# A change to a kernel

A Trainium2 kernel in raw Bass. Each change is traced through the code before it is run; then its result is given, and at the end why.

## The inputs

From the reference program:

~~~python
D_MODEL = 1024
BATCH = 1
SEQ = 512
DEPTH = 1
MIX_WIDTH = D_MODEL
HEAD_DIM = 64
N_HEADS = (MIX_WIDTH // 2) // HEAD_DIM
N_KV_HEADS = 2
ATTN_WIDTH = N_HEADS * HEAD_DIM
KV_WIDTH = N_KV_HEADS * HEAD_DIM
CONV_CH = MIX_WIDTH - ATTN_WIDTH
CONV_GROUPS = CONV_CH // HEAD_DIM
CONV_W = 31
IN_WIDTH = ATTN_WIDTH + 2 * KV_WIDTH + 2 * CONV_CH
Q_BLOCK = 128
GRID_W = 64
ROPE_THETA = 10000.0
ROPE_AXIS_DIM = HEAD_DIM // 2
N_KEYS = 128
N_EXPERTS = N_KEYS * N_KEYS
PEER_HEADS = 8
PEER_DQ = 256
PEER_TOPK = 16
TOKEN_CHUNK = 128
EPS = 1e-6
NORM_EPS = 1e-6
RWKV_HEAD = 64
RWKV_HEADS = D_MODEL // RWKV_HEAD
RWKV_DIM = RWKV_HEADS * RWKV_HEAD
DECAY_LORA = 64
ICLR_LORA = 64
GATE_LORA = 160
GN_EPS = 64e-5
RWKV_SPLIT = (RWKV_DIM, RWKV_DIM, RWKV_DIM, DECAY_LORA, ICLR_LORA, GATE_LORA)
RWKV_COLS = sum(RWKV_SPLIT)
NSA_HEAD = 64
NSA_HEADS = D_MODEL // NSA_HEAD
NSA_GROUPS = 4
NSA_HPG = NSA_HEADS // NSA_GROUPS
NSA_KV = NSA_GROUPS * NSA_HEAD
CMP_BLOCK = 32
SLC_BLOCK = 64
def setup_inputs(seed=0):
    out = dict(first_inputs(seed))
    for name, value in second_inputs(seed + 1).items():
        if name != "x":
            out[name + "_2"] = value
    return out
def setup_inputs(seed=0):
    import zlib
    import numpy as np
    out = dict(_drawn_inputs(seed))
    spreads = {}
    factors = {'q_norm_g': 7.224,
     'k_norm_g': 7.859,
     'conv_ln_b': 3.293,
     'rwkv_ln_b_2': 3.805,
     'cmp_pos_k_2': 8.0,
     'ffn_conv_b_2': 3.555}
    for name, (base, spread) in spreads.items():
        noise = np.random.default_rng([zlib.crc32(name.encode()), seed]).standard_normal(out[name].shape)
        drawn = base * np.exp(spread * noise) if base else spread * noise
        out[name] = __import__('jax').numpy.asarray(drawn.astype(out[name].dtype))
    for name, factor in factors.items():
        out[name] = (out[name] * factor).astype(out[name].dtype)
    return out
~~~

## The kernel

This version passes the check below. Parts that the changes do not touch are left out, as marked.

~~~python
import math
from contextlib import ExitStack
import numpy as np
import concourse.bass as bass
from concourse import mybir
F32 = mybir.dt.float32
BF16 = mybir.dt.bfloat16
U32 = mybir.dt.uint32
ALU = mybir.AluOpType
ACT = mybir.ActivationFunctionType
AX = mybir.AxisListType.X
P = 128
D = 1024
S = 512
NT = S // P
KD = D // P
EPS = 1e-6
HD = 64
NH, NKV = 8, 2
ATT = NH * HD
QKV = ATT + 2 * NKV * HD
CONV_CH = 512
KC = CONV_CH // P
TAPS = 31
PAD = (TAPS - 1) // 2
GRID_W = 64
ROPE_THETA = 10000.0
PH, TOPK, NKEYS = 8, 16, 128
# ... lines 29 to 66 left out
class Core:
    def __init__(self, nc, dram, ctx):
        self.nc, self.dram, self.ctx = nc, dram, ctx
        self.ps = ctx.enter_context(nc.psum_tensor("banks", [P, 8, 512], F32))
        self.sems = []
    def sb(self, name, shape, dt=F32):
        return self.ctx.enter_context(self.nc.sbuf_tensor(name, shape, dt))
    def sem(self, name):
        self.sems.append(self.nc.alloc_semaphore(name))
        return self.sems[-1]
# ... lines 77 to 83 left out
def load_constants(k):
# ... lines 85 to 90 left out
    loaded = k.sem("constants_loaded")
    with nc.Block() as block:
        @block.sync
        def _(sp):
            sp.dma_start(k.x[:], k.dram["x"].rearrange("(t p) d -> p t d", p=P)).then_inc(loaded, 16)
            sp.dma_start(k.cols[:], k.dram["cols"]).then_inc(loaded, 16)
            sp.dma_start(k.ident[:], k.dram["ident"]).then_inc(loaded, 16)
            sp.wait_ge(loaded, 48)
def normalize_to_columns(k, name, gain, keep=None):
    nc, ps = k.nc, k.ps
    with ExitStack() as stage:
        xn = stage.enter_context(nc.sbuf_tensor(f"{name}_scaled", [P, NT, D], F32))
        st = stage.enter_context(nc.sbuf_tensor(f"{name}_stats", [P, 4, NT], F32))
        squares = k.sem(f"{name}_squares")
# ... lines 105 to 112 left out
        with nc.Block() as block:
            if keep is not None:
                @block.sync
                def _(sp):
                    sp.dma_start(row[:], k.dram[gain].unsqueeze(0).to_broadcast([P, D])).then_inc(row_landed, 16)
            @block.scalar
            def _(act):
                for t in range(NT // 2):
                    act.activation(xn[:, t, :], k.x[:, t, :], ACT.Square, accum_out=st[:, 0, t:t + 1]).then_inc(squares, 1)
                act.wait_ge(stats, 1)
                act.activation(st[:, 2, :], st[:, 1, :], ACT.Sqrt).then_inc(root, 1)
                for d in range(KD):
                    act.wait_ge(turned, d + 1)
                    act.activation(k.xh[:, d, :], ps[:, d, :], ACT.Copy, scale=k.col(gain, d)).then_inc(hi_done, 1)
            @block.vector
            def _(dve):
                for t in range(NT // 2, NT):
                    dve.tensor_tensor_reduce(xn[:, t, :], k.x[:, t, :], k.x[:, t, :], 1.0, 0.0, ALU.mult, ALU.add,
                                             st[:, 0, t:t + 1]).then_inc(squares, 1)
                dve.wait_ge(squares, NT)
                dve.tensor_scalar(st[:, 1, :], st[:, 0, :], 1.0 / D, EPS, ALU.mult, ALU.add).then_inc(stats, 1)
                dve.wait_ge(root, 1)
                dve.reciprocal(st[:, 3, :], st[:, 2, :]).then_inc(stats, 1)
                dve.wait_ge(stats, 2)
                for t in range(NT):
                    dve.tensor_scalar(xn[:, t, :], k.x[:, t, :], st[:, 3, t:t + 1], None, ALU.mult).then_inc(scaled, 1)
# ... lines 139 to 147 left out
            def _(pe):
                for t in range(NT):
                    pe.wait_ge(scaled, t + 1)
                    for d in range(KD):
                        last = pe.transpose(ps[:, d, t * P:(t + 1) * P], xn[:, t, d * P:(d + 1) * P], k.ident[:])
                        if t == NT - 1:
                            last.then_inc(turned, 1)
class Chunks:
    def __init__(self, count, width, weights_stationary, source, take, ops=4):
        self.count, self.width, self.stationary = count, width, weights_stationary
        self.source = source
        self.take = take
        self.ops = ops
        self.helper = None
def stream_product(k, name, runs, kt=KD, acts=None, helper=None, helper_frees=False, helper_waits=None, takes=4,
# ... lines 163 to 170 left out
    with ExitStack() as stage:
# ... lines 172 to 187 left out
        def each(eng, body, first=0):
# ... lines 189 to 192 left out
        with nc.Block() as block:
            if zeroed is not None:
                @block.gpsimd
                def _(pool):
                    tensors, done = zeroed
                    for t in tensors:
                        ins = pool.memset(t, 0.0)
                    ins.then_inc(done, 1)
            @block.sync
            def _(sp):
                def load(c, slot, turn, r, local):
                    if at(c, 2):
                        sp.wait_ge(lo_done, c + (QS - 2))
                    for a, src in r.source(local):
                        sp.dma_start(raw[:, slot, :, a:a + src.shape[-1]], src).then_inc(landed[slot], 16)
                for q, rows in enumerate(quarters):
                    for a, src in runs[0].source(0):
                        sp.dma_start(raw[:, 0, rows, a:a + src.shape[-1]], src[:, rows]).then_inc(first_landed[q], 16)
# ... lines 211 to 219 left out
            def _(act):
                def high(c, slot, turn, r, local):
                    if isinstance(c, int) and c == 0:
                        for q, rows in enumerate(quarters):
                            act.wait_ge(first_landed[q], 16 * pieces[0])
                            act.copy(wh[:, 0, rows, 0:r.width], raw[:, 0, rows, 0:r.width]).then_inc(hi_done, 1)
# ... lines 226 to 229 left out
                    act.copy(wh[:, slot, :, 0:r.width], raw[:, slot, :, 0:r.width]).then_inc(hi_done, 1)
                def help_chunk(c, slot, r, local):
                    for j in range(r.ops):
# ... lines 233 to 235 left out
                        assist = r.helper or helper
                        assist(act, local, j, ps[:, 4 * slot + j, :]).then_inc(helped, 1)
                if helper is None:
                    for c in range(min(2, total)):
                        r, s = [(r, s) for r, s in zip(runs, starts) if s <= c][-1]
# ... lines 241 to 243 left out
                high(0, 0, 0, runs[0], 0)
                def step(c, slot, turn, r, local):
                    high(c, slot, turn, r, local)
                    if isinstance(local, int) and local == 0:
                        before = runs[runs.index(r) - 1]
                        help_chunk(c - 1, 1 - slot, before, before.count - 1)
                    else:
                        help_chunk(c - 1, 1 - slot, r, local - 1)
                r, s = [(r, s) for r, s in zip(runs, starts) if s <= 1][-1]
                step(1, 1, 0, r, 1 - s)
                each(act, step, 2)
                help_chunk(total - 1, (total - 1) % 2, runs[-1], runs[-1].count - 1)
            @block.vector
            def _(dve):
# ... lines 258 to 267 left out
                def take_chunk(c, slot, r, local):
                    for j in range(r.ops):
                        if helper is not None:
# ... lines 271 to 276 left out
                low(0, 0, runs[0])
                for r, s in zip(runs, starts):
# ... lines 279 to 281 left out
                    if s > 0:
                        before = runs[runs.index(r) - 1]
                        low(s, s % 2, r)
                        take_chunk(s - 1, (s - 1) % 2, before, before.count - 1)
                    pairs(dve, s + 1, s + r.count, step)
                take_chunk(total - 1, (total - 1) % 2, runs[-1], runs[-1].count - 1)
            @block.tensor
            def _(pe):
# ... lines 290 to 302 left out
                def product(c, slot, turn, r, local):
                    pe.wait_ge(lo_done, c + QS)
                    for j in range(r.ops):
                        if at(c, 2):
                            pe.wait_ge(helped if helper_frees else taken, 4 * c + (j - 7))
                        rows_of_bank(slot, r, j, slice(0, kt)).then_inc(ready, 1)
                for q, rows in enumerate(quarters):
                    pe.wait_ge(lo_done, q + 1)
                    for j in range(runs[0].ops):
                        m = rows_of_bank(0, runs[0], j, rows)
                        if q == QS - 1:
                            m.then_inc(ready, 1)
                if total > 1:
                    r, s = [(r, s) for r, s in zip(runs, starts) if s <= 1][-1]
                    product(1, 1, 0, r, 1 - s)
                each(pe, product, 2)
def weight_columns(w, first, width):
    view = w.rearrange("(k p) n -> p k n", p=P)
# ... lines 321 to 337 stand in the diff
        rowsum = sb("att_rowsum", [P, NT, NH])
        inv = sb("att_inv", [P, NT, NH])
        prob = sb("att_prob", [P, 2, S])
        probTh = sb("att_prob_t_hi", [P, 2, NT, P], BF16)
        probTl = sb("att_prob_t_lo", [P, 2, NT, P], BF16)
# ... lines 343 to 362 stand in the diff
        maxed = k.sem("att_maxed")
        expd = k.sem("att_exp")
        p_turned = k.sem("att_p_turned")
        p_kept = k.sem("att_p_kept")
        p_low = k.sem("att_p_low")
# ... lines 368 to 373 left out
        conv_last_done = k.sem("conv_last_tile_taps_done")
# ... lines 375 to 377 left out
        conv_turned = k.sem("conv_turned")
        conv_root = k.sem("conv_root")
        conv_scaled = k.sem("conv_scaled")
        conv_back = k.sem("conv_back")
        conv_act = k.sem("conv_act")
# ... lines 383 to 396 stand in the diff
                    w = k.cols[:, CONV_AT + j * TAPS + i:CONV_AT + j * TAPS + i + 1]
                    if i == 0:
                        pool.tensor_scalar(cv[:, j, :], hp[:, j, 0:S], w, k.col("conv_b", j), ALU.mult, ALU.add
                                           ).then_inc(conv_last_done, 1)
                        continue
                    if i >= 3:
                        pool.wait_ge(conv_last_done, i - 1)
                    pool.tensor_scalar(tap_in[:, i % 2, :], hp[:, j, i:i + S], w, None, ALU.mult).then_inc(tap_ready, 1)
                    pool.wait_ge(tap_ready, i)
                    pool.wait_ge(conv_last_done, i)
# ... lines 407 to 447 stand in the diff
                    w = k.cols[:, CONV_AT + j * TAPS + i:CONV_AT + j * TAPS + i + 1]
                    src = hp[:, j, i:i + S]
                    if i == 0:
                        ins = dve.tensor_scalar(cv[:, j, :], src, w, k.col("conv_b", j), ALU.mult, ALU.add)
                    else:
                        dve.wait_ge(conv_done, n - KC + 2)
                        ins = dve.scalar_tensor_tensor(cv[:, j, :], src, w, cv[:, j, :], ALU.mult, ALU.add)
                    ins.then_inc(conv_done, 1)
                def over_sums(t):
                    dve.wait_ge(summed, NH * (t + 1))
                    link(dve.reciprocal(inv[:, t, :], rowsum[:, t, :]))
                    dve.tensor_tensor(att[:, t, :].rearrange("p (h e) -> p h e", e=HD),
                                      ps[:, 6 + t % 2, :].rearrange("p (h e) -> p h e", e=HD),
                                      inv[:, t, :].unsqueeze(2).to_broadcast([P, NH, HD]), ALU.mult).then_inc(normed, 1)
# ... lines 462 to 468 left out
                dve.tensor_tensor(vl[:], qkv[:, :, NQK * HD:], vh[:], ALU.subtract).then_inc(v_low, 1)
                for u, (t, h) in enumerate(units):
                    dve.wait_ge(scored, u + 1)
                    dve.tensor_reduce(negmax[:, t, h:h + 1], ps[:, u % 2, :], AX, ALU.max, negate=True).then_inc(maxed, 1)
                    if u < TAPS:
                        for j in range(KC - 1):
                            tap(u * (KC - 1) + j)
# ... lines 476 to 489 left out
                link(dve.tensor_scalar(ln[:, 0, :], mv[:, :, 1], EPS, None, ALU.add))
                dve.wait_ge(conv_root, 1)
                link(dve.reciprocal(ln[:, 2, :], ln[:, 1, :]))
                for t in range(NT):
                    dve.tensor_scalar(cv[:, t, :], ps[:, 4 + t, :], mv[:, t, 0:1], ln[:, 2, t:t + 1],
                                      ALU.subtract, ALU.mult).then_inc(conv_scaled, 1)
                for c in range(KC):
                    dve.wait_ge(conv_act, 2 * c + 2)
# ... lines 498 to 507 stand in the diff
                for c in range(2):
                    act.copy(kT[:, c, :], ps[:, 4 + c, :]).then_inc(qk_kept, 1)
                def exponent(u):
                    t, h = units[u]
                    act.wait_ge(maxed, u + 1)
# ... lines 513 to 516 left out
                def keep(u):
# ... lines 518 to 520 left out
                    act.copy(probTh[:, u % 2], ps[:, 2 + u % 2, :].rearrange("p (s t) -> p s t", t=P)).then_inc(p_kept, 1)
                act.copy(vh[:], qkv[:, :, NQK * HD:]).then_inc(v_high, 1)
                exponent(0)
                for u in range(NU):
                    if u + 1 < NU:
                        exponent(u + 1)
                    keep(u)
# ... lines 528 to 534 stand in the diff
                    act.activation(silu[:, c, :], ps[:, c, :], ACT.Silu, bias=k.col("conv_ln_b", c),
                                   scale=k.col("conv_ln_g", c)).then_inc(conv_act, 1)
                    act.wait_ge(conv_act, 2 * c + 1)
                    act.copy(k.xh[:, 4 + c, :], silu[:, c, :]).then_inc(conv_act, 1)
            @block.tensor
            def _(pe):
                for t in range(NT):
                    pe.wait_ge(rotated, t + 1)
                    for c in range(6):
                        last = pe.transpose(ps[:, c, t * P:(t + 1) * P], rot[:, t, c * P:(c + 1) * P], k.ident[:])
# ... lines 545 to 586 left out
                pe.wait_ge(conv_done, (KC - 1) * TAPS)
                pe.wait_ge(conv_last_done, TAPS)
                for t in range(NT):
                    for c in range(KC):
# ... lines 591 to 593 left out
                for c in range(KC):
# ... lines 595 to 598 left out
DVE_LN_STEP = 4 + 4 * NT + NT + NT + 2
def pick_experts(k, pq, sel, rows):
    nc, ps = k.nc, k.ps
    NHH = 2 * PH
    with ExitStack() as stage:
        def sb(name, shape, dt=F32):
            return stage.enter_context(nc.sbuf_tensor(name, shape, dt))
# ... lines 606 to 616 left out
        half = sb("pair_halves", [P, 2, PH * TOPK], U32)
# ... lines 618 to 623 left out
        loaded = k.sem("pick_loaded")
        scored = k.sem("keys_scored")
        kept = k.sem("keys_kept")
        steps = k.sem("pick_steps")
# ... lines 628 to 644 left out
        with nc.Block() as block:
            @block.sync
            def _(sp):
                sp.dma_start(keys[:], k.dram["keys"].rearrange("h p n -> p h n")).then_inc(loaded, 16)
                sp.dma_start(iota16[:], k.dram["iota"][:, 0:TOPK]).then_inc(loaded, 16)
                def load(i):
                    if i >= 4:
                        sp.wait_ge(u_lo, i - 3)
                    sp.dma_start(u_raw[:, i % 4], k.dram["u"][GROUP * i + GROUP - 1:GROUP * (i + 1)].rearrange("i p c n -> p (i c) n")
                                 ).then_inc(u_landed[i % 4], 16)
# ... lines 655 to 664 left out
            def _(pool):
                for i in range(EARLY):
                    pool.wait_ge(u_hi, i + 1)
                    if i >= 2:
                        pool.wait_ge(h_ready, i - 1)
                    pool.tensor_tensor(ul[:, i % 2], u_raw[:, i % 4], uh[:, i % 2], ALU.subtract).then_inc(u_lo, 1)
            @block.tensor
            def _(pe):
                pe.wait_ge(loaded, 32)
# ... lines 674 to 707 left out
            def _(act):
# ... lines 709 to 716 left out
                def u_high(i):
# ... lines 718 to 722 left out
                    act.copy(uh[:, i % 2], u_raw[:, i % 4]).then_inc(u_hi, 1)
# ... lines 724 to 746 left out
            def _(dve):
                dve.wait_ge(loaded, 32)
# ... lines 749 to 758 left out
                count = [0]
                def link(ins):
                    count[0] += 1
                    ins.then_inc(steps, 1)
                    dve.wait_ge(steps, count[0])
# ... lines 764 to 806 left out
class ExpertRows:
    def __init__(self, k, ctx):
        def sb(name, shape, dt=F32):
            return ctx.enter_context(k.nc.sbuf_tensor(name, shape, dt))
        self.v_raw = sb("v_raw", [P, GROUP, D])
        self.ge_in = sb("gelu_early_rows", [P, 2, DT])
        self.first = sb("first_tile_normed", [P, D])
        self.index = sb("first_tile_rows", [P, 2, PH * TOPK], U32)
        self.gates = sb("first_tile_gates", [P, PH * TOPK])
        self.v_landed = [k.sem(f"v_landed{j}") for j in range(GROUP)]
        self.ge_landed = [k.sem(f"gelu_landed{s}") for s in range(2)]
# ... lines 818 to 823 left out
def spread_gates(k, sel, rows):
# ... lines 825 to 828 left out
    with ExitStack() as stage:
# ... lines 830 to 832 left out
        first = stage.enter_context(nc.sbuf_tensor("one_hot_first", [P, 2, NB // TI, NKEYS, TI], BF16))
        second = stage.enter_context(nc.sbuf_tensor("one_hot_second", [P, 2, NB // TI, NKEYS, TI], BF16))
# ... lines 835 to 837 left out
        loaded = k.sem("spread_loaded")
# ... lines 839 to 847 left out
        with nc.Block() as block:
            @block.sync
            def _(sp):
                sp.dma_start(iota[:], k.dram["iota"]).then_inc(loaded, 16)
# ... lines 852 to 902 left out
            def _(act):
                act.copy(sel16[:, 2], sel[:, 2]).then_inc(gate_hi, 1)
                act.copy(sel16[:, 0:2], sel[:, 0:2]).then_inc(halves, 1)
                act.wait_ge(loaded, 16)
                act.copy(iota_t[:], iota[:].unsqueeze(2).to_broadcast([P, NKEYS, TI])).then_inc(halves, 1)
# ... lines 908 to 925 left out
def run_experts(k, rows):
# ... lines 927 to 929 left out
    with ExitStack() as stage:
        def sb(name, shape, dt=F32):
            return stage.enter_context(nc.sbuf_tensor(name, shape, dt))
# ... lines 933 to 973 left out
        with nc.Block() as block:
# ... lines 975 to 998 left out
            def _(sp):
# ... lines 1000 to 1004 left out
                def load(g, slot, turn):
# ... lines 1006 to 1022 left out
            def _(act):
                def u_high(g, slot, turn, j):
                    act.wait_ge(u_landed[slot * LIVE + j], 16 * turn + 16)
                    act.copy(uh[:, j], u_raw[:, slot * LIVE + j]).then_inc(u_hi, 1)
                def v_high(g, j):
# ... lines 1028 to 1030 left out
                    act.copy(vh[:, j, :], v_raw[:, j, :]).then_inc(v_hi, 1)
                def group(g, slot, turn):
                    for j in range(GROUP):
# ... lines 1034 to 1049 left out
                        act.copy(wh[:, j, :], gh[:, j % 2, :]).then_inc(w_hi, 1)
# ... lines 1051 to 1061 left out
            def _(dve):
# ... lines 1063 to 1076 left out
                def group(g, slot, turn):
                    for j in range(GROUP):
# ... lines 1079 to 1087 left out
                        if j < LIVE:
                            dve.wait_ge(ge_done, LIVE * g + (j + 1))
                            src = ge[:, (slot + j) % 2, :]
                        else:
                            dve.wait_ge(ge_landed[slot], 16 * turn + 16)
                            src = ge_in[:, slot, :]
# ... lines 1094 to 1149 left out
def add_columns(k):
    nc, ps = k.nc, k.ps
    with ExitStack() as stage:
# ... lines 1153 to 1155 left out
        with nc.Block() as block:
            @block.scalar
            def _(act):
                for b in (0, 2, 4):
                    act.copy(flat[:, b * 512:(b + 1) * 512], ps[:, b, :]).then_inc(by_act, 1)
            @block.vector
            def _(dve):
                for b in (1, 3, 5):
                    dve.tensor_copy(flat[:, b * 512:(b + 1) * 512], ps[:, b, :]).then_inc(by_dve, 1)
                for n in range(2 * (NT - 1)):
                    h, t = divmod(n, NT - 1)
                    dve.wait_ge(turned, n + 1)
                    cols = slice(h * 512, (h + 1) * 512)
                    dve.tensor_tensor(k.x[:, t + 1, cols], ps[:, (6 + n) % 8, :], k.x[:, t + 1, cols], ALU.add).then_inc(added, 1)
            @block.tensor
            def _(pe):
                for n in range(2 * (NT - 1)):
                    h, t = divmod(n, NT - 1)
                    pe.wait_ge(by_act, (2, 3)[h])
                    pe.wait_ge(by_dve, (1, 3)[h])
                    for c in range(4):
                        last = pe.transpose(ps[:, (6 + n) % 8, c * P:(c + 1) * P],
                                            acc[:, 4 * h + c, t * P:(t + 1) * P], k.ident[:])
                    last.then_inc(turned, 1)
def scale_tokens(k, name, src, gain, residual):
    nc = k.nc
    with ExitStack() as stage:
        rows = stage.enter_context(nc.sbuf_tensor(f"{name}_gain", [P, D], F32))
        tmp = stage.enter_context(nc.sbuf_tensor(f"{name}_tmp", [P, NT, D], F32))
        st = stage.enter_context(nc.sbuf_tensor(f"{name}_st", [P, 4, NT], F32))
        loaded, squares, steps, root, scaled = [k.sem(f"{name}_{s}") for s in
                                                ("loaded", "squares", "steps", "root", "scaled")]
        with nc.Block() as block:
            @block.sync
            def _(sp):
                sp.dma_start(rows[:], k.dram[gain].unsqueeze(0).to_broadcast([P, D])).then_inc(loaded, 16)
            @block.scalar
            def _(act):
                for t in range(NT // 2):
                    act.activation(tmp[:, t, :], src[:, t, :], ACT.Square, accum_out=st[:, 0, t:t + 1]).then_inc(squares, 1)
                act.wait_ge(steps, 1)
                act.activation(st[:, 2, :], st[:, 1, :], ACT.Sqrt).then_inc(root, 1)
            @block.vector
            def _(dve):
                for t in range(NT // 2, NT):
                    dve.tensor_tensor_reduce(tmp[:, t, :], src[:, t, :], src[:, t, :], 1.0, 0.0, ALU.mult, ALU.add,
                                             st[:, 0, t:t + 1]).then_inc(squares, 1)
                dve.wait_ge(squares, NT)
                dve.tensor_scalar(st[:, 1, :], st[:, 0, :], 1.0 / D, EPS, ALU.mult, ALU.add).then_inc(steps, 1)
                dve.wait_ge(root, 1)
                dve.reciprocal(st[:, 3, :], st[:, 2, :]).then_inc(steps, 1)
                dve.wait_ge(steps, 2)
                dve.wait_ge(loaded, 16)
                for t in range(NT):
                    dst = tmp[:, t, :] if residual else k.x[:, t, :]
                    dve.scalar_tensor_tensor(dst, src[:, t, :], st[:, 3, t:t + 1], rows[:],
# ... lines 1212 to 1218 left out
                def _(pool):
                    for t in range(NT // 2):
                        pool.wait_ge(scaled, t + 1)
                        pool.tensor_tensor(k.x[:, t, :], tmp[:, t, :], k.x[:, t, :], ALU.add)
def block_one(k):
    nc = k.nc
    normalize_to_columns(k, "norm1", "norm1_g")
    with ExitStack() as stage:
# ... lines 1227 to 1239 stand in the diff
    stream_product(k, "w_out", [Chunks(2, 512, False, weight_columns(k.dram["w_out"], 0, 512), add_to_x)])
    experts = ExitStack()
    rows = ExpertRows(k, experts)
    normalize_to_columns(k, "norm2", "norm2_g", keep=rows.first[:])
    with ExitStack() as stage:
        sel = stage.enter_context(nc.sbuf_tensor("picked_columns", [P, 3, DT], F32))
        with ExitStack() as inner:
            pq = inner.enter_context(nc.sbuf_tensor("peer_queries", [P, 2 * PH, S], F32))
            stream_product(k, "peer_wq", [Chunks(4, 512, True, weight_columns(k.dram["peer_wq"], 0, 512),
                                                 lambda eng, c, j, bank: eng.tensor_copy(pq[:, 4 * c + j, :], bank)
                                                 if isinstance(c, int) else
                                                 eng.tensor_copy(pq[:, bass.ds(4 * c + j, 1), :], bank.unsqueeze(1)))])
# ... lines 1252 to 1261 left out
def rwkv_squash(k, z, tables):
    landed, squashed = k.sem("z_low_rank_landed"), k.sem("z_low_rank_squashed")
    with k.nc.Block() as block:
        @block.sync
        def _(sp):
            for n in range(RZ - 3 * KD):
                rows = min(P, RW_COLS - (3 * KD + n) * P)
                sp.dma_start(z[0:rows, n, :], k.dram["z"][3 * KD + n, 0:rows]).then_inc(landed, 16)
            tables.load(k, sp)
        @block.scalar
        def _(act):
            act.wait_ge(landed, 16 * (RZ - 3 * KD))
            act.activation(z[0:64, 0, :], z[0:64, 0, :], ACT.Tanh)
            act.activation(z[:, 1, :], z[:, 1, :], ACT.Sigmoid)
            act.activation(z[0:32, 2, :], z[0:32, 2, :], ACT.Sigmoid).then_inc(squashed, 1)
            act.wait_ge(squashed, 1)
def rwkv_names():
# ... lines 1279 to 1281 left out
    return {
# ... lines 1283 to 1300 left out
        "finish": {
            "vector": ["-", "-", "centred", "-", "variance", "-", "normed", "-", "-", "out", "out_lo"],
            "scalar": ["y", "squares", "gn_root", "out_hi"],
# ... lines 1304 to 1307 left out
class RwkvSteps:
    def __init__(self, eng, engine, sems):
        self.eng, self.engine, self.sems = eng, engine, sems
        self.tile, self.n = {}, {}
    def begin(self, part, j):
        self.tile[part], self.n[part] = j, 0
    def done(self, part, ins, name="-", hold=False):
# ... lines 1315 to 1318 left out
        if hold:
            self.eng.wait_ge(self.sems[part, self.engine], len(names) * self.tile[part] + self.n[part])
    def wait(self, part, engine, j, name, before=0):
        names = RW_NAMES[part][engine]
        self.eng.wait_ge(self.sems[part, engine], len(names) * j + (names.index(name) + 1 - before * len(names)))
# ... lines 1324 to 1330 left out
class RwkvTables:
    def __init__(self, k, ctx):
        def sb(name, shape, dt=F32):
            return ctx.enter_context(k.nc.sbuf_tensor(name, shape, dt))
        self.ones_h = sb("head_ones", [P, P])
        self.tri = sb("tri_masks", [P, 2, P], U32)
        self.dbl = sb("doubling_masks", [P, STAGES, 2, P // 2], U32)
        self.loaded = k.sem("rw_loaded")
    def load(self, k, sp):
        parts = [(self.ones_h[:], k.dram["head_ones"]), (self.tri[:], k.dram["tri_masks"]),
                 (self.dbl[:], k.dram["doubling_masks"])]
        for dst, src in parts:
            sp.dma_start(dst, src).then_inc(self.loaded, 16)
def rwkv_heads(k, low_z, oh, ol, tables, shared, nsa_out):
# ... lines 1345 to 1348 left out
    with ExitStack() as stage:
        def sb(name, shape, dt=F32):
            return stage.enter_context(nc.sbuf_tensor(name, shape, dt))
# ... lines 1352 to 1371 left out
        X = sb("inv", [P, 2, 2, NCH, P], BF16)
# ... lines 1373 to 1377 left out
        st = sb("state", [P, 2, HD])
# ... lines 1379 to 1395 left out
        loaded = tables.loaded
# ... lines 1397 to 1404 left out
        w_in = k.dram["w_in_2"].rearrange("(k p) n -> p k n", p=P)
# ... lines 1406 to 1414 left out
        with nc.Block() as block:
            @block.sync
            def _(sp):
                steps = RwkvSteps(sp, "sync", sems)
                def load_pair(j):
# ... lines 1420 to 1427 left out
                    for dst, src in ((w[0:64, 0, :], k.dram["rwkv_w2_2"][:, cols]), (w[64:P, 0, :], k.dram["rwkv_a2_2"][:, cols]),
                                     (w[:, 1, :], k.dram["rwkv_g2_2"][0:P, cols]), (w[0:32, 2, :], k.dram["rwkv_g2_2"][P:, cols])):
                        sp.dma_start(dst, src).then_inc(wj_landed[j % 2], 16)
                def load_gate(p):
                    if p >= 3:
                        sp.wait_ge(w_low, p - 2)
                    c, half = divmod(p, 2)
                    if p < 2 * KD:
                        src = w_in[:, :, first_gate + half * D + c * P:first_gate + half * D + (c + 1) * P]
                    else:
                        src = w_nsa[:, :, (p - 2 * KD) * P:(p - 2 * KD + 1) * P]
                    sp.dma_start(raw[:, p % 3], src).then_inc(w_landed[p % 3], 16)
# ... lines 1440 to 1473 left out
            def _(pool):
                pool.memset(ones[:], 1.0)
                pool.memset(fac2[:], 1.0)
                pool.memset(G2[0], 0.0).then_inc(cleared, 1)
                pool.wait_ge(spilled, 16)
                pool.memset(G2[1], 0.0).then_inc(cleared, 1)
                for p in range(3 * KD):
                    pool.wait_ge(w_high, p + 1)
                    pool.tensor_tensor(wl[:, p % 2], raw[:, p % 3], wh[:, p % 2], ALU.subtract).then_inc(w_low, 1)
            @block.vector
            def _(dve):
                steps = RwkvSteps(dve, "vector", sems)
                dve.wait_ge(loaded, 48)
                dve.wait_ge(cleared, 1)
                dve.memset(eye[:, 1], 0.0)
                dve.tensor_copy(eye[:, 0], k.ident[:].unsqueeze(1).to_broadcast([P, NCH, P])).then_inc(cleared, 1)
# ... lines 1490 to 2023 left out
def nsa_projection(k, q, ckv, ks, kw, v, gl):
# ... lines 2025 to 2038 left out
    def take_compressed(dve, c, j, bank):
        for g in range(2):
            dst = ckv[:, j // 2, 2 * (j % 2) + g, :]
# ... lines 2042 to 2072 left out
    ], zeroed=(empty, zeros))
def nsa_compress(k, ckv, kc, vblk):
    nc, ps = k.nc, k.ps
    with ExitStack() as stage:
        def sb(name, shape):
            return stage.enter_context(nc.sbuf_tensor(name, shape, F32))
# ... lines 2079 to 2087 left out
        loaded, cleared, summed, biased, hidden, spread, second = [
            k.sem(f"cmp_{s}") for s in ("loaded", "cleared", "summed", "biased", "hidden", "spread", "second")]
        with nc.Block() as block:
            @block.sync
            def _(sp):
                sp.dma_start(pos[:], k.dram["cmp_pos"]).then_inc(loaded, 16)
                for n, name in enumerate(("cmp_w1_k", "cmp_w1_v")):
                    sp.dma_start(w1[:, n], k.dram[name].rearrange("(j p) h -> p j h", p=P)).then_inc(landed[n], 16)
                for n, name in enumerate(("cmp_w2_k", "cmp_w2_v")):
                    for half in range(2):
                        sp.dma_start(w2[:, n, half, :], k.dram[name]).then_inc(loaded, 16)
            @block.gpsimd
            def _(pool):
                pool.memset(hid[:], 0.0)
                pool.memset(vblk[:], 0.0).then_inc(cleared, 1)
# ... lines 2103 to 2142 left out
            def _(act):
                act.wait_ge(cleared, 1)
                for n in range(2):
                    act.wait_ge(biased, n + 1)
                    act.activation(hid[:, n, :, 0:N_CMP], ps[:, n, 0:NSA_G * N_CMP].rearrange("p (g n) -> p g n", g=NSA_G),
                                   ACT.Gelu_apprx_tanh, bias=bias[:, n:n + 1]).then_inc(hidden, 1)
def nsa_compressed_attention(k, q, kc, vblk, gl, gates, ob):
    nc, ps = k.nc, k.ps
    H = NSA_HEADS
    with ExitStack() as stage:
        def sb(name, shape):
            return stage.enter_context(nc.sbuf_tensor(name, shape, F32))
# ... lines 2155 to 2157 left out
        st = sb("cmp_stats", [P, 4, H])
        pT = sb("cmp_prob_t", [P, 2, NSA_G, P])
        loaded, scored, steps, shifted, expd, weighted, turned, kept, out = [
            k.sem(f"cmpatt_{s}") for s in ("loaded", "scored", "steps", "shifted", "expd", "weighted", "turned", "kept", "out")]
        gated = k.sem("nsa_gates")
        summed = k.sem("cmpatt_summed")
        with nc.Block() as block:
            @block.sync
            def _(sp):
                sp.dma_start(tabs[:], k.dram["cmp_tables"]).then_inc(loaded, 16)
# ... lines 2168 to 2198 left out
            def _(dve):
                dve.wait_ge(loaded, 16)
                count = [0]
                def link(ins):
                    count[0] += 1
                    ins.then_inc(steps, 1)
                    dve.wait_ge(steps, count[0])
# ... lines 2206 to 2244 left out
def nsa_causal_and_rwkv_in(k, q, ks, kw, v, gates, ob):
    nc, ps = k.nc, k.ps
    H = NSA_HEADS
# ... lines 2248 to 2259 left out
    with ExitStack() as stage:
        def sb(name, shape, dt=F32):
            return stage.enter_context(nc.sbuf_tensor(name, shape, dt))
# ... lines 2263 to 2278 left out
        loaded, biased, scored, shifted, expd, turned, kept_high, kept_low, summed, steps, merged = [
            k.sem(f"nsa_{s}") for s in ("loaded", "biased", "scored", "shifted", "expd", "turned", "kept_high", "kept_low",
                                        "summed", "steps", "merged")]
# ... lines 2282 to 2285 left out
        w_in = k.dram["w_in_2"].rearrange("(k p) n -> p k n", p=P)
        def keys(t):
            return P * (t + 1)
        with nc.Block() as block:
            @block.sync
            def _(sp):
                def load(p):
                    if p >= 3:
                        sp.wait_ge(w_low, p - 2)
                    sp.dma_start(raw[:, p % 3, :, 0:width(p)], w_in[:, :, p * P:p * P + width(p)]).then_inc(landed[p % 3], 16)
# ... lines 2296 to 2436 left out
            def _(dve):
                count = [0]
                def link(ins):
                    count[0] += 1
                    ins.then_inc(steps, 1)
                    dve.wait_ge(steps, count[0])
# ... lines 2443 to 2472 left out
                def mix(p):
# ... lines 2474 to 2501 left out
        def _(sp):
            for n, part in enumerate((hi, lo)):
                sp.wait_ge((high, low)[n], KD)
                sp.dma_start(k.dram["nsa_parts"][:, n], part[:]).then_inc(stored, 16)
            sp.wait_ge(stored, 32)
        @block.tensor
        def _(pe):
            for d in range(KD):
                for t in range(NT):
                    last = pe.transpose(ps[:, d, t * P:(t + 1) * P], ob[:, t, d * P:(d + 1) * P], k.ident[:])
                last.then_inc(turned, 1)
        @block.scalar
        def _(act):
            for d in range(KD):
                act.wait_ge(turned, d + 1)
                act.copy(hi[:, d, :], ps[:, d, :]).then_inc(high, 1)
        @block.vector
        def _(dve):
            for d in range(KD):
                dve.wait_ge(high, d + 1)
                dve.tensor_tensor(lo[:, d, :], ps[:, d, :], hi[:, d, :], ALU.subtract).then_inc(low, 1)
def merge_branches(k, oa, mh, ml):
    nc = k.nc
    with ExitStack() as stage:
# ... lines 2526 to 2528 left out
        steps = k.sem("branch_steps")
        landed = [k.sem(f"branch_gates_landed{n}") for n in range(KD // 2)]
        count = [0]
# ... lines 2532 to 2537 left out
        def helper(act, c, j, bank):
# ... lines 2539 to 2544 left out
            def link(ins):
                count[0] += 1
                ins.then_inc(steps, 1)
                dve.wait_ge(steps, count[0])
# ... lines 2549 to 2557 left out
def feed_forward(k, ph, pl):
    nc = k.nc
    with ExitStack() as stage:
# ... lines 2561 to 2564 left out
        steps = k.sem("ffn_steps")
# ... lines 2566 to 2568 left out
            def _(dve):
                dve.memset(zin[:, :, 0:2], 0.0)
# ... lines 2571 to 2574 left out
        def helper(act, c, j, bank):
# ... lines 2576 to 2582 left out
        def take(dve, c, j, bank):
            tile = 2 * c + (j % 2 + KF * (j // 2))
            n = [(0, 2, 4, 9)[j]]
            def link(ins):
                n[0] += 1
                ins.then_inc(steps, 1)
                dve.wait_ge(steps, NSTEP * c + n[0])
# ... lines 2590 to 2601 left out
            dst = bass.ds(2 * c + (j - 2), 1)
# ... lines 2603 to 2606 left out
def block_two(k):
    nc = k.nc
    normalize_to_columns(k, "mix_pre", "norm_mix_pre_2")
    with ExitStack() as mixing:
        def sb(name, shape, dt=F32, stage=mixing):
            return stage.enter_context(nc.sbuf_tensor(name, shape, dt))
# ... lines 2613 to 2702 left out
def lay_out(inputs):
# ... lines 2704 to 2707 left out
    gains = np.concatenate([np.tile(f["q_norm_g"], NH), np.tile(f["k_norm_g"], NKV)])
# ... lines 2709 to 2722 left out
def shape_tables():
# ... lines 2724 to 2728 left out
    sin = np.concatenate([-np.sin(ang[0]), np.sin(ang[0]), -np.sin(ang[1]), np.sin(ang[1])], axis=1)
# ... lines 2730 to 2749 left out
        def _(sp):
            sp.dma_start(k.dram["out"].rearrange("(t p) d -> p t d", p=P), k.x[:]).then_inc(stored, 16)
            sp.wait_ge(stored, 16)
# ... lines 2753 to 2757 left out
    dram = {n: nc.dram_tensor(f"in_{n}", a.shape, mybir.dt.from_np(a.dtype), kind="ExternalInput").ap()
            for n, a in arrays.items()}
# ... lines 2760 to 2769 left out
~~~

## The check

Each version is built for the chip and then run in the instruction-level simulator with its race detector on. The run must end, and the outputs must be finite and agree with the reference within bounds. A version can fail by a data race, a semaphore race, a deadlock, NaN or inf, wrong values, a read of memory that it has not written, or a refusal by the build. The simulator fills memory that was never written with NaN and refuses most reads of bytes that still belong to an earlier tile.

## Change 1, to the kernel above

~~~diff
--- before.py
+++ after.py
@@ -321,17 +321,81 @@
     def source(local):
         return [(0, view[:, :, bass.ds(local * width + first, width)])]
     return source
-def mix_heads_and_conv(k, qkv, ag):
+NQK = NH + NKV
+class MixIn:
+    def __init__(self, k, ctx, qkv, ag):
+        def sb(name, shape):
+            return ctx.enter_context(k.nc.sbuf_tensor(name, shape, F32))
+        self.k, self.qkv, self.ag = k, qkv, ag
+        self.rope = sb("rope", [P, NT, 2 * HD])
+        self.gains = sb("qk_gains", [P, NQK * HD])
+        self.sq = sb("qk_squares", [P, NT, NQK * HD])
+        self.st = sb("qk_stats", [P, 4, NT, NQK])
+        self.rot = sb("qk_rotated", [P, NT, ATT + 4 * HD])
+        self.hp = sb("conv_in", [P, KC, S + 2 * PAD])
+        self.loaded = k.sem("mix_loaded")
+        self.steps = k.sem("mix_dve_steps")
+        self.qk_root = k.sem("qk_root")
+        self.glu_done = k.sem("glu_done")
+        self.padded = k.sem("conv_padded")
+        self.rotated = k.sem("qk_rotated_tiles")
+        self.count = 0
+    def load(self, sp):
+        sp.dma_start(self.rope[:], self.k.dram["rope"].rearrange("(t p) c -> p t c", p=P)).then_inc(self.loaded, 16)
+        sp.dma_start(self.gains[:], self.k.dram["qk_gains"]).then_inc(self.loaded, 16)
+    def link(self, dve, ins):
+        self.count += 1
+        ins.then_inc(self.steps, 1)
+        dve.wait_ge(self.steps, self.count)
+    def keep_qkv(self, act, c, j, bank):
+        return act.copy(self.qkv[:, j, c * (QKV // 2):(c + 1) * (QKV // 2)], bank[:, 0:QKV // 2])
+    def keep_glu(self, act, c, j, bank):
+        if c == 0 and j == 0:
+            act.wait_ge(self.steps, 3)
+            act.activation(self.st[:, 2], self.st[:, 1], ACT.Sqrt).then_inc(self.qk_root, 1)
+        if c == 0:
+            return act.copy(self.ag[:, j, :], bank)
+        return act.activation(self.ag[:, KC + j, :], bank, ACT.Sigmoid)
+    def squares(self, dve, c, j, bank):
+        if (c, j) != (1, NT - 1):
+            return
+        qk, st = self.qkv[:, :, 0:NQK * HD], self.st
+        self.link(dve, dve.tensor_tensor(self.sq[:], qk, qk, ALU.mult))
+        self.link(dve, dve.tensor_reduce(st[:, 0], self.sq[:].rearrange("p t (h e) -> p t h e", e=HD), AX, ALU.add))
+        self.link(dve, dve.tensor_scalar(st[:, 1], st[:, 0], 1.0 / HD, EPS, ALU.mult, ALU.add))
+    def rotate_or_gate(self, dve, c, j, bank):
+        if c == 1:
+            dve.tensor_tensor(self.hp[:, j, PAD:PAD + S], self.ag[:, j, :], self.ag[:, KC + j, :], ALU.mult
+                              ).then_inc(self.glu_done, 1)
+            return
+        t, qkv, st, sq, rope, rot = j, self.qkv, self.st, self.sq, self.rope, self.rot
+        if t == 0:
+            dve.wait_ge(self.qk_root, 1)
+            self.link(dve, dve.reciprocal(st[:, 3], st[:, 2]))
+            dve.wait_ge(self.loaded, 32)
+        q3 = qkv[:, t, 0:NQK * HD].rearrange("p (h e) -> p h e", e=HD)
+        self.link(dve, dve.tensor_tensor(q3, q3, st[:, 3, t, :].unsqueeze(2).to_broadcast([P, NQK, HD]), ALU.mult))
+        self.link(dve, dve.tensor_tensor(qkv[:, t, 0:NQK * HD], qkv[:, t, 0:NQK * HD], self.gains[:], ALU.mult))
+        sin = rope[:, t, HD:].rearrange("p (a s e) -> p a s e", a=2, s=2)
+        for half in range(2):
+            src = qkv[:, t, 0:NQK * HD].rearrange("p (h a s e) -> p h a s e", a=2, s=2, e=16)
+            dst = sq[:, t, :].rearrange("p (h a s e) -> p h a s e", a=2, s=2, e=16)
+            ins = dve.tensor_tensor(dst[:, :, :, half, :], src[:, :, :, 1 - half, :],
+                                    sin[:, :, half, :].unsqueeze(1).to_broadcast([P, NQK, 2, 16]), ALU.mult)
+        self.link(dve, ins)
+        self.link(dve, dve.tensor_tensor(q3, q3, rope[:, t, 0:HD].unsqueeze(1).to_broadcast([P, NQK, HD]), ALU.mult))
+        dve.tensor_tensor(rot[:, t, 0:ATT], qkv[:, t, 0:ATT], sq[:, t, 0:ATT], ALU.add)
+        kd = rot[:, t, ATT:].rearrange("p (v c e) -> p v c e", v=NKV, c=2)
+        for c in range(2):
+            ins = dve.tensor_tensor(kd[:, :, c, :], qkv[:, t, ATT:NQK * HD].rearrange("p (v e) -> p v e", e=HD),
+                                    sq[:, t, ATT:NQK * HD].rearrange("p (v e) -> p v e", e=HD), ALU.add)
+        ins.then_inc(self.rotated, 1)
+def mix_heads_and_conv(k, mix):
     nc, ps = k.nc, k.ps
-    NQK = NH + NKV
+    qkv, rot, hp, glu_done, rotated = mix.qkv, mix.rot, mix.hp, mix.glu_done, mix.rotated
     with ExitStack() as stage:
         def sb(name, shape, dt=F32):
             return stage.enter_context(nc.sbuf_tensor(name, shape, dt))
-        rope = sb("rope", [P, NT, 2 * HD])
-        gains = sb("qk_gains", [P, NQK * HD])
-        sq = sb("qk_squares", [P, NT, NQK * HD])
-        st = sb("qk_stats", [P, 4, NT, NQK])
-        rot = sb("qk_rotated", [P, NT, ATT + 4 * HD])
         qT = sb("q_columns", [P, 4, S])
         kT = sb("k_columns", [P, 2, S])
         negmax = sb("att_negmax", [P, NT, NH])
@@ -343,20 +407,12 @@
         vh = sb("att_v_hi", [P, NT, NKV * HD], BF16)
         vl = sb("att_v_lo", [P, NT, NKV * HD], BF16)
         att = sb("att_out", [P, NT, ATT])
-        hp = sb("conv_in", [P, KC, S + 2 * PAD])
         cv = sb("conv_acc", [P, KC, S])
         tap_in = sb("conv_product", [P, 2, S])
         bn = sb("conv_bn", [P, NT, 6])
         mv = sb("conv_mean_var", [P, NT, 2])
         ln = sb("conv_ln", [P, 3, NT])
         silu = sb("conv_silu", [P, KC, S])
-        loaded = k.sem("mix_loaded")
-        steps = k.sem("mix_dve_steps")
-        qk_root = k.sem("qk_root")
-        glu_gate = k.sem("glu_gate")
-        padded = k.sem("conv_padded")
-        glu_done = k.sem("glu_done")
-        rotated = k.sem("qk_rotated_tiles")
         qk_turned = k.sem("qk_turned")
         qk_kept = k.sem("qk_kept")
         scored = k.sem("att_scored")
@@ -383,14 +439,8 @@
         units = [(t, h) for t in range(NT) for h in range(NH)]
         NU = len(units)
         with nc.Block() as block:
-            @block.sync
-            def _(sp):
-                sp.dma_start(rope[:], k.dram["rope"].rearrange("(t p) c -> p t c", p=P)).then_inc(loaded, 16)
-                sp.dma_start(gains[:], k.dram["qk_gains"]).then_inc(loaded, 16)
             @block.gpsimd
             def _(pool):
-                pool.memset(hp[:, :, 0:PAD], 0.0)
-                pool.memset(hp[:, :, PAD + S:], 0.0).then_inc(padded, 1)
                 j = KC - 1
                 pool.wait_ge(glu_done, KC)
                 for i in range(TAPS):
@@ -407,41 +457,8 @@
                     pool.tensor_tensor(cv[:, j, :], cv[:, j, :], tap_in[:, i % 2, :], ALU.add).then_inc(conv_last_done, 1)
             @block.vector
             def _(dve):
-                count = [0]
                 def link(ins):
-                    count[0] += 1
-                    ins.then_inc(steps, 1)
-                    dve.wait_ge(steps, count[0])
-                qk = qkv[:, :, 0:NQK * HD]
-                link(dve.tensor_tensor(sq[:], qk, qk, ALU.mult))
-                link(dve.tensor_reduce(st[:, 0], sq[:].rearrange("p t (h e) -> p t h e", e=HD), AX, ALU.add))
-                link(dve.tensor_scalar(st[:, 1], st[:, 0], 1.0 / HD, EPS, ALU.mult, ALU.add))
-                dve.wait_ge(qk_root, 1)
-                link(dve.reciprocal(st[:, 3], st[:, 2]))
-                dve.wait_ge(loaded, 32)
-                for t in range(NT):
-                    q3 = qkv[:, t, 0:NQK * HD].rearrange("p (h e) -> p h e", e=HD)
-                    link(dve.tensor_tensor(q3, q3, st[:, 3, t, :].unsqueeze(2).to_broadcast([P, NQK, HD]), ALU.mult))
-                    link(dve.tensor_tensor(qkv[:, t, 0:NQK * HD], qkv[:, t, 0:NQK * HD], gains[:], ALU.mult))
-                    sin = rope[:, t, HD:].rearrange("p (a s e) -> p a s e", a=2, s=2)
-                    for half in range(2):
-                        src = qkv[:, t, 0:NQK * HD].rearrange("p (h a s e) -> p h a s e", a=2, s=2, e=16)
-                        dst = sq[:, t, :].rearrange("p (h a s e) -> p h a s e", a=2, s=2, e=16)
-                        ins = dve.tensor_tensor(dst[:, :, :, half, :], src[:, :, :, 1 - half, :],
-                                                sin[:, :, half, :].unsqueeze(1).to_broadcast([P, NQK, 2, 16]), ALU.mult)
-                    link(ins)
-                    link(dve.tensor_tensor(q3, q3, rope[:, t, 0:HD].unsqueeze(1).to_broadcast([P, NQK, HD]), ALU.mult))
-                    dve.tensor_tensor(rot[:, t, 0:ATT], qkv[:, t, 0:ATT], sq[:, t, 0:ATT], ALU.add)
-                    kd = rot[:, t, ATT:].rearrange("p (v c e) -> p v c e", v=NKV, c=2)
-                    for c in range(2):
-                        ins = dve.tensor_tensor(kd[:, :, c, :],
-                                                qkv[:, t, ATT:NQK * HD].rearrange("p (v e) -> p v e", e=HD),
-                                                sq[:, t, ATT:NQK * HD].rearrange("p (v e) -> p v e", e=HD), ALU.add)
-                    ins.then_inc(rotated, 1)
-                dve.wait_ge(padded, 1)
-                for j in range(KC):
-                    dve.wait_ge(glu_gate, j + 1)
-                    dve.tensor_tensor(hp[:, j, PAD:PAD + S], ag[:, j, :], ag[:, KC + j, :], ALU.mult).then_inc(glu_done, 1)
+                    mix.link(dve, ins)
                 dve.wait_ge(glu_done, KC)
                 def tap(n):
                     i, j = divmod(n, KC - 1)
@@ -498,10 +515,6 @@
                     dve.tensor_tensor(k.xl[:, 4 + c, :], silu[:, c, :], k.xh[:, 4 + c, :], ALU.subtract)
             @block.scalar
             def _(act):
-                act.wait_ge(steps, 3)
-                act.activation(st[:, 2], st[:, 1], ACT.Sqrt).then_inc(qk_root, 1)
-                for j in range(KC):
-                    act.activation(ag[:, KC + j, :], ag[:, KC + j, :], ACT.Sigmoid).then_inc(glu_gate, 1)
                 act.wait_ge(qk_turned, 1)
                 for c in range(4):
                     act.activation(qT[:, c, :], ps[:, c, :], ACT.Copy, scale=HD ** -0.5).then_inc(qk_kept, 1)
@@ -528,7 +541,7 @@
                 for c in range(4):
                     act.wait_ge(att_turned, c + 1)
                     act.copy(k.xh[:, c, :], ps[:, c, :]).then_inc(att_hi, 1)
-                act.wait_ge(steps, DVE_LN_STEP)
+                act.wait_ge(mix.steps, DVE_LN_STEP)
                 act.activation(ln[:, 1, :], ln[:, 0, :], ACT.Sqrt).then_inc(conv_root, 1)
                 for c in range(KC):
                     act.wait_ge(conv_back, c + 1)
@@ -1227,13 +1240,13 @@
         qkv = stage.enter_context(nc.sbuf_tensor("qkv_tokens", [P, NT, QKV], F32))
         ag = stage.enter_context(nc.sbuf_tensor("glu_columns", [P, 2 * KC, S], F32))
         w = k.dram["w_in"]
-        stream_product(k, "w_in", [
-            Chunks(2, QKV // 2, False, weight_columns(w, 0, QKV // 2),
-                   lambda eng, c, j, bank: eng.tensor_copy(qkv[:, j, c * (QKV // 2):(c + 1) * (QKV // 2)], bank[:, 0:QKV // 2])),
-            Chunks(2, 512, True, weight_columns(w, QKV, 512),
-                   lambda eng, c, j, bank: eng.tensor_copy(ag[:, 4 * c + j, :], bank)),
-        ])
-        mix_heads_and_conv(k, qkv, ag)
+        mix = MixIn(k, stage, qkv, ag)
+        runs = [Chunks(2, QKV // 2, False, weight_columns(w, 0, QKV // 2), mix.squares),
+                Chunks(2, 512, True, weight_columns(w, QKV, 512), mix.rotate_or_gate)]
+        runs[0].helper, runs[1].helper = mix.keep_qkv, mix.keep_glu
+        stream_product(k, "w_in", runs, helper=mix.keep_qkv, helper_frees=True, beside=mix.load,
+                       zeroed=([mix.hp[:, :, 0:PAD], mix.hp[:, :, PAD + S:]], mix.padded))
+        mix_heads_and_conv(k, mix)
     def add_to_x(eng, c, j, bank):
         cols = bass.ds(c * 512, 512)
         return eng.tensor_tensor(k.x[:, j, cols], bank, k.x[:, j, cols], ALU.add)
~~~

### Trace

1. Hunks in order.
 - `mix_heads_and_conv(k, qkv, ag)` gives way to class `MixIn`. It holds `rope`, `gains`, `sq`, `st`, `rot`, `hp`, six semaphores and the step count, plus methods for ACT (`keep_qkv`, `keep_glu`), DVE (`squares`, `rotate_or_gate`) and SP (`load`). `NQK` becomes global.
 - Local buffers and semaphores leave the mix stage, and `glu_gate` disappears.
 - SP loads and the two pad memsets leave the mix block.
 - The DVE statistics, rotation, pad wait and GLU product leave; `link` forwards to `mix.link`.
 - The ACT Sqrt and Sigmoids leave.
 - `act.wait_ge(steps, DVE_LN_STEP)` becomes `mix.steps`.
 - `block_one` calls `stream_product` with `helper`, `helper_frees=True`, `beside` and `zeroed`.

2. Chunk indexing. There are four chunks: run 0 holds 0 and 1, run 1 holds 2 and 3. ACT runs `high(0)`, then `step(1, 1, 0, r, 1 - s)` with s=0, which is `high(1)` and `help_chunk(0, 0, r, 0)`. At chunk 2, local is 0, so `before` is run 0 and the call is `help_chunk(1, 1, runs[0], 1)`. At chunk 3 it is `help_chunk(2, 0, runs[1], 0)`, and the tail is `help_chunk(3, 1, runs[1], 1)`. The line `assist = r.helper or helper` picks `keep_qkv` for 0 and 1, and `keep_glu` for 2 and 3, with the local index as `c`. Could `c` be symbolic? The body of `each` is left out. The symbolic case would break `c == 0`, but `step` itself needs an integer local at a run's start, and on DVE the old lambda sliced `qkv` with plain `c * (QKV // 2)` in runs of the same length.

3. Deadlock question: `keep_glu` at c=0, j=0 does `act.wait_ge(self.steps, 3)`. The three increments come from `squares` at (1, 3).
 DVE order is low 0, low 1, take 0, low 2, take 1, low 3, take 2, take 3. ACT order is high 0, high 1, help 0, high 2, help 1, high 3, help 2, help 3.
 Take 1 needs help 1 and low 2 needs high 2; both precede ACT's wait in help 2. Low 3 comes after take 1 and its high 3 is already issued, so ACT's wait is met at value 3. Then Sqrt raises `qk_root` to 1, and DVE's take 2 waits for exactly that. No cycle closes here.

4. PE in the same schedule: `pe.wait_ge(helped if helper_frees else taken, 4 * c + (j - 7))`. For c=2, j=0 it needs 1, for c=2, j=3 it needs 4, and for c=3, j=3 it needs 8. Bank `4 * slot + j` for c=2, j=0 is bank 0, last read by help 0, j=0, which is increment 1. The last case is bank 7, read by help 1, j=3, which is increment 8. So each bank is released by its reader.
 Does DVE also read a bank, which `helped` would not cover? `squares` and `rotate_or_gate` never use `bank`. ACT is the only PSUM reader, and no bank has two readers.
 ACT's `high(2)` may wait on products of chunk 0, which depend on no help; `high(3)` on chunk 1's, likewise.

5. Do DVE reads of `qkv` find it finished? `squares` runs at chunk 1, j=3 and reads all four token tiles. Their writers are help 0 and help 1, eight ACT instructions. `take_chunk` has `if helper is not None:` with its body left out; the natural bound there is the eighth `helped`, but its count is not printed. Under it, columns 0:384 and 384:768 of tile 3 are both written, covering NQK*HD=640. The first write of `qkv` by DVE is in take 2, later still, so it cannot meet an ACT write. `st[:, 1]` to ACT passes by `steps`, `st[:, 2]` back by `qk_root`; both are instruction-attached increments.

6. GLU: at take 3, j, DVE reads `ag[:, j, :]` (help 2, j) and `ag[:, KC + j, :]` (help 3, j), the latter written by Sigmoid from the bank. Column first + 512 gives the gate half, as `4 * c + j` did before, so the values are the same. The removed `glu_gate` waits are replaced by the helper wait of step 5.

7. The return values: `squares` and the rotation branch return None. Would something call `.then_inc(taken, ...)` on it? Those lines of `take_chunk` are left out. With `helper_frees` the printed PE waits no longer consult `taken`, so nothing printed needs that increment. The parameter `beside` is likewise in left-out lines of the signature; `zeroed` is seen in the body. Neither shows a fault.

8. Rotation on DVE, tile 0: reciprocal linked, `loaded` 32 (two DMAs, both full increments; the Trainium skill's DMA page makes the complete count the one that proves landing), then four links. The two `half` writes are on one in-order queue and only the second increments; the following operation waits on it. `rot` reads `qkv` after the cosine link. `sq[:, t, :]` overwrites squares already reduced, since link 2 was waited for. Tile 3 behaves alike.
 Counts: 3 + 1 + 16 = 20 links in this block. `mix.count` is carried into the mix block, where over_sums adds four. `DVE_LN_STEP` = 4 + 16 + 4 + 4 + 2 = 30, unchanged in composition.

9. Pads. `dve.wait_ge(padded, 1)` was removed and no engine waits on `mix.padded` now in printed code. Pool writes `hp[:, :, 0:PAD]` and the tail; DVE writes `PAD:PAD + S` in the same block, disjoint bytes. The first reads of pads are taps in the next block, by DVE and by Pool. GPSIMD core-to-core ordering matters across Pool instructions, but the block boundary intervenes. Is that boundary an order? In `scale_tokens` Pool writes `k.x` with no increment whatsoever, and later blocks read it; the kernel rests on the end of a Block joining engines. So the pads are ordered.
 The same join covers `rot` for PE's transposes and `hp` for the taps. PE's `rotated` and the `glu_done` waits are met on entry: 4 and KC=4.

10. Names in the mix block: `qkv, rot, hp, glu_done, rotated` are bound; `steps`, `ag` and `rope` appear no longer in printed lines there. `TAPS`, `NQK` resolve globally. Operands: `bank[:, 0:384]` is ACT reading PSUM, writing fp32 SBUF; Pool touches only SBUF. All legal.

11. Space: live data during `w_in` grows by 2048+2560+10240+640+12288+8672 = 36448 bytes per partition, beside a stage without the attention buffers. In the mix block the total is unchanged. Semaphores drop by one.

12. Weighing. Nothing printed fails. The riskiest new access is DVE's read of all four token tiles of `qkv` inside the stream, closed by `assist(...).then_inc(helped, 1)` together with the helper wait in `take_chunk`, whose bound is unseen. Second is the pads without a `padded` wait, closed by the block end. The forecast is a pass, with residual doubt on the left-out `take_chunk` tail.

Verdict before the run: it passes the check (chance of passing: 80 in 100).

### Result

The version passed the check. It also gave the right result on a Trainium2 chip.

## Why change 1 passed

A near version failed with a data race:

~~~text
RaceCondition: Single-core race (core 0)
READ(conv_in) without proper synchronization with prior op WRITE(conv_in) which is Pool instruction #5, but this READ is only synchronized with Pool instructions through #4.
Prior Instruction I-751 :  PL Memset out=[dt.float32@conv_in_set:[[2168, 128], [542, 4], [1, 15]]] mode=Const constant=0 
[cut]
~~~

From that version to this one:

~~~diff
--- before.py
+++ after.py
@@ -338,4 +338,5 @@
         self.qk_root = k.sem("qk_root")
         self.glu_done = k.sem("glu_done")
+        self.padded = k.sem("conv_padded")
         self.rotated = k.sem("qk_rotated_tiles")
         self.count = 0
@@ -413,5 +414,4 @@
         ln = sb("conv_ln", [P, 3, NT])
         silu = sb("conv_silu", [P, KC, S])
-        padded = k.sem("conv_padded")
         qk_turned = k.sem("qk_turned")
         qk_kept = k.sem("qk_kept")
@@ -442,6 +442,4 @@
             @block.gpsimd
             def _(pool):
-                pool.memset(hp[:, :, 0:PAD], 0.0)
-                pool.memset(hp[:, :, PAD + S:], 0.0).then_inc(padded, 1)
                 j = KC - 1
                 pool.wait_ge(glu_done, KC)
@@ -462,5 +460,4 @@
                 def link(ins):
                     mix.link(dve, ins)
-                dve.wait_ge(padded, 1)
                 dve.wait_ge(glu_done, KC)
                 def tap(n):
@@ -1248,5 +1245,6 @@
                 Chunks(2, 512, True, weight_columns(w, QKV, 512), mix.rotate_or_gate)]
         runs[0].helper, runs[1].helper = mix.keep_qkv, mix.keep_glu
-        stream_product(k, "w_in", runs, helper=mix.keep_qkv, helper_frees=True, beside=mix.load)
+        stream_product(k, "w_in", runs, helper=mix.keep_qkv, helper_frees=True, beside=mix.load,
+                       zeroed=([mix.hp[:, :, 0:PAD], mix.hp[:, :, PAD + S:]], mix.padded))
         mix_heads_and_conv(k, mix)
     def add_to_x(eng, c, j, bank):
~~~

The most fragile place is the Pool engine's first conv tap, `pool.tensor_scalar(cv[:, j, :], hp[:, j, 0:S], ...)`, which reads pad columns that Pool itself zeroes. Here `zeroed=([mix.hp[:, :, 0:PAD], mix.hp[:, :, PAD + S:]], mix.padded)` puts both memsets in the `w_in` block, so the end of that block orders them before the tap.

In the near version the memsets stood in the mix block directly before `pool.wait_ge(glu_done, KC)`. The GLU products had moved into the `w_in` block, so that wait was already met and ordered nothing after the memsets. The message names a Pool memset of `conv_in` with 4 runs of 15 columns, instruction #5, and a read synchronized only through #4. The reader is not named. It is likely Pool's own tap, since Vector still had `dve.wait_ge(padded, 1)`.

In the kernel before the change the same lines were safe: Vector waited for `padded` before the products that raised `glu_done`, so Pool's wait on `glu_done` covered the memsets.

The rule, from the message: a read must be synchronized past the write. If the reader is Pool's tap, issuing both on Pool did not count. The near version on a chip: not run.

The trace in hindsight. Step 9 decided it: the pads have no `padded` wait left, and "the block boundary intervenes" is what orders them. It did not say that the old chain from `padded` through Vector to `glu_done` had also protected Pool's own tap.

Recounted: waits 1, 4 and 8 on `helped`; 20 links in the first block; 30 for `DVE_LN_STEP`; 36448 bytes; seven semaphores removed and six added.

Steps 2, 3, 5 and 7 rested partly on left-out lines: `each`, the DVE step, `take_chunk`, and the `beside` parameter. The pass settles those doubts for the checker, and the correct result on the chip agrees.

To carry over. When a producer moves to an earlier block, check each remaining wait on its semaphore: a wait that is already met no longer orders other writes that it used to cover transitively, including an engine's own memsets.
